# A change to a kernel

A Trainium2 kernel in Tile for eight cores. Each change is traced through the code before it is run; then its result is given, and at the end why.

## The inputs

From the reference program:

~~~python
D_MODEL = 1024
BATCH = 1
SEQ = 256
DEPTH = 1
HEAD_DIM = 64
SWA_Q_HEADS = 8
SWA_KV_HEADS = 2
SWA_GROUP = SWA_Q_HEADS // SWA_KV_HEADS
WINDOW = 128
FOX_HEADS = 8
Q_BLOCK = 128
N_EXPERTS = 32
TOP_K = 4
D_FF = D_MODEL
SWIGLU_LIMIT = 7.0
SWIGLU_ALPHA = 1.702
EXPERT_BLOCK = 256
LN_EPS = 1e-5
DEEPNORM_ALPHA = (2.0 * DEPTH) ** 0.25
DEEPNORM_BETA = (8.0 * DEPTH) ** -0.25
SWA_Q_W = SWA_Q_HEADS * HEAD_DIM
SWA_KV_W = SWA_KV_HEADS * HEAD_DIM
FOX_W = FOX_HEADS * HEAD_DIM
IN_SPLITS = (SWA_Q_W, SWA_KV_W, SWA_KV_W, FOX_W, FOX_W, FOX_W, FOX_HEADS, D_MODEL, D_MODEL)
IN_WIDTH = sum(IN_SPLITS)
kernel_name = 'hybrid_swa_sink_fox_moe_deepnorm'
_drawn_inputs = setup_float32
def setup_float32(seed: int = 0) -> dict:
    key = jax.random.key(0)
    ks = jax.random.split(key, 20)
    beta = DEEPNORM_BETA
    def dense(k, shape, fan_in, scale=1.0):
        return jax.random.normal(k, shape, jnp.float32) * (scale * fan_in ** -0.5)
    kin = jax.random.split(ks[0], len(IN_SPLITS))
    in_scales = (1.0, 1.0, beta, 1.0, 1.0, beta, 1.0, 1.0, 1.0)
    w_in = jnp.concatenate([dense(kin[i], (DEPTH, D_MODEL, w), D_MODEL, in_scales[i]) for i, w in enumerate(IN_SPLITS)], axis=-1)
    return {
        'x': jax.random.normal(ks[1], (BATCH, SEQ, D_MODEL), jnp.float32),
        'w_in': w_in,
        'b_forget': 2.0 + 4.0 * jax.random.uniform(ks[2], (DEPTH, FOX_HEADS), jnp.float32),
        'sink': 0.5 * jax.random.normal(ks[3], (DEPTH, SWA_KV_HEADS, SWA_GROUP), jnp.float32),
        'w_proj_swa': dense(ks[4], (DEPTH, SWA_Q_W, D_MODEL), SWA_Q_W, beta),
        'w_proj_fox': dense(ks[5], (DEPTH, FOX_W, D_MODEL), FOX_W, beta),
        'w_out': dense(ks[6], (DEPTH, D_MODEL, D_MODEL), D_MODEL, beta),
        'ln1_g': 1.0 + 0.02 * jax.random.normal(ks[7], (DEPTH, D_MODEL), jnp.float32),
        'ln1_b': 0.02 * jax.random.normal(ks[8], (DEPTH, D_MODEL), jnp.float32),
        'w_router': dense(ks[9], (DEPTH, D_MODEL, N_EXPERTS), D_MODEL),
        'b_router': 0.01 * jax.random.normal(ks[10], (DEPTH, N_EXPERTS), jnp.float32),
        'w_gate_up': dense(ks[11], (DEPTH, N_EXPERTS, D_MODEL, 2 * D_FF), D_MODEL, beta),
        'b_gate_up': 0.01 * jax.random.normal(ks[12], (DEPTH, N_EXPERTS, 2 * D_FF), jnp.float32),
        'w_down': dense(ks[13], (DEPTH, N_EXPERTS, D_FF, D_MODEL), D_FF, beta),
        'b_down': 0.01 * jax.random.normal(ks[14], (DEPTH, N_EXPERTS, D_MODEL), jnp.float32),
        'ln2_g': 1.0 + 0.02 * jax.random.normal(ks[15], (DEPTH, D_MODEL), jnp.float32),
        'ln2_b': 0.02 * jax.random.normal(ks[16], (DEPTH, D_MODEL), jnp.float32),
    }
def setup_float32(seed=0):
    import zlib
    import numpy as np
    out = dict(_drawn_inputs(seed))
    spreads = {}
    factors = {'b_forget': 41.224,
     'sink': 24.195,
     'b_router': 6.54,
     'b_gate_up': 26.253,
     'b_down': 8.0,
     'ln2_g': 8.11,
     'ln2_b': 8.14}
    for name, (base, spread) in spreads.items():
        noise = np.random.default_rng([zlib.crc32(name.encode()), seed]).standard_normal(out[name].shape)
        drawn = base * np.exp(spread * noise) if base else spread * noise
        out[name] = __import__('jax').numpy.asarray(drawn.astype(out[name].dtype))
    for name, factor in factors.items():
        out[name] = (out[name] * factor).astype(out[name].dtype)
    return out
def setup_inputs():
    return {k: jnp.asarray(v).astype(jnp.bfloat16) for k, v in setup_float32(0).items()}
~~~

## The kernel

This version passes the check below. Parts that the changes do not touch are left out, as marked.

~~~python
import numpy as np
from concourse import mybir
import concourse.bass as bass
BF = mybir.dt.bfloat16
F32 = mybir.dt.float32
I32 = mybir.dt.int32
OP = mybir.AluOpType
AF = mybir.ActivationFunctionType
AX = mybir.AxisListType
C8 = ("core_a", "core_b", "hbm")
GROUPS = [list(range(8))]
ALPHA = 2.0 ** 0.25
EPS = 1e-5
NEG = -1.0e30
CAP = 64
NCH = 25
NCH2 = 4
NA = 6
NB1 = 3
NB2 = 4
ORDER = [(0, 0), (0, 1), (1, 0), (0, 2), (1, 1), (0, 3), (1, 2), (1, 3)]
PAYW = 98
NG = 4
PIECES = [(0, 2), (2, 3), (3, 4)]
def input_shard_spec():
    return {
        "w_gate_up": (None, C8, None, None),
        "b_gate_up": (None, C8, None),
        "w_down": (None, C8, None, None),
        "b_down": (None, C8, None),
        "w_proj_swa": (None, None, C8),
        "w_proj_fox": (None, None, C8),
        "w_out": (None, None, C8),
    }
# ... lines 35 to 55 left out
def kernel(tc, ins, outs):
    nc = tc.nc
    V, S, T, P, Y = nc.vector, nc.scalar, nc.tensor, nc.gpsimd, nc.sync
# ... lines 59 to 72 left out
    ):
        spc = tc.sbuf_pool(name="sp", bufs=1)
        G1 = cp.tile([128, 8, 256], BF, name="G1")
        G2 = cp.tile([128, 8, 256], BF, name="G2")
        G3 = cp.tile([128, 8, 2, PAYW], F32, name="G3")
# ... lines 78 to 82 left out
        def exchange(i, dst, src, pattern="R p f -> S p R f", kind="repeat"):
            r = cc.sems[i]
            inc = cc.remote_dma_broadcast_einops(dst, src, remote_sem=r, **{kind: pattern})
            cc.wait_inc(r, inc, acquire=[dst])
        sp = spc.__enter__()
        def bank(name, dt=F32):
            n = 512 if dt == F32 else 1024
            return pp.tile([128, n], dt, name=name, tag="bank")
        flags = cp.tile([128, 16], F32, name="flags")
        xs = cp.tile([128, 2, 1024], BF, name="xs")
        xv = ins["x"][0].rearrange("(t p) d -> p t d", p=128)
        Y.dma_start(out=xs[:, 0, :], in_=xv[:, 0, :])
        S.dma_start(out=xs[:, 1, :], in_=xv[:, 1, :])
        wps = cp.tile([128, 4, 128], BF, name="wps")
        wpf = cp.tile([128, 4, 128], BF, name="wpf")
        S.dma_start(out=wps[:].rearrange("p (t i) n -> p t (i n)", i=2), in_=ins["w_proj_swa"][0].rearrange("(t p i) n -> p t (i n)", p=128, i=2))
        S.dma_start(out=wpf[:].rearrange("p (t i) n -> p t (i n)", i=2), in_=ins["w_proj_fox"][0].rearrange("(t p i) n -> p t (i n)", p=128, i=2))
        Y.dma_start(out=flags[:], in_=flags_d[bass.ds(pid, 1), :, :].rearrange("o p f -> (o p) f"))
        wkv = sp.tile([128, 8, 512], BF, name="wkv")
        wq = sp.tile([128, 8, 256], BF, name="wq")
        wf = sp.tile([128, 8, 4], BF, name="wf")
        wg = sp.tile([128, 8, 256], BF, name="wg")
        wv = w_in.rearrange("(k p) n -> p k n", p=128)
        Y.dma_start(out=wf[:], in_=wv[:, :, bass.ds(u * 4 + 2304, 4)])
        bfg = cp.tile([1, 4], BF, name="bfg")
        Y.dma_start(out=bfg[:], in_=ins["b_forget"][:, bass.ds(u * 4, 4)])
        snk = cp.tile([1, 4], BF, name="snk")
        Y.dma_start(out=snk[:], in_=ins["sink"][0, bass.ds(u, 1), :])
        for h in range(2):
            kk = slice(4 * h, 4 * h + 4)
            Y.dma_start(out=wkv[:, kk, 0:256], in_=wv[:, kk, bass.ds(k_off, 256)])
            Y.dma_start(out=wkv[:, kk, 256:512], in_=wv[:, kk, bass.ds(v_off, 256)])
        Y.dma_start(out=wq[:], in_=wv[:, :, bass.ds(q_off, 256)])
        Y.dma_start(out=wg[:, :, 0:128], in_=wv[:, :, bass.ds(pid * 128 + 2312, 128)])
        Y.dma_start(out=wg[:, :, 128:256], in_=wv[:, :, bass.ds(pid * 128 + 3336, 128)])
        wo = cp.tile([128, 8, 128], BF, name="wo")
        Y.dma_start(out=wo[:], in_=ins["w_out"][0].rearrange("(k p) n -> p k n", p=128))
        bt = cp.tile([128, 4, 128], BF, name="bt")
        bd = cp.tile([4, 1024], BF, name="bd")
        lnr = cp.tile([4, 4, 256], BF, name="lnr")
        plan = [(kind, e, k) for kind, e in ORDER for k in range(8 if kind == 0 else 4)]
        chunks = {}
        def load_chunk(i):
            kind, e, k = plan[i]
            if NCH <= i < NCH + NCH2:
                w = sp.tile([128, 2048], BF, name=f"w{i}", tag="wchunk2", bufs=NCH2)
            else:
                w = wp.tile([128, 2048], BF, name=f"w{i}", tag="wchunk", bufs=NCH)
            if kind == 0:
                d = Y.dma_start(out=w[:], in_=ins["w_gate_up"][0, e, k * 128:(k + 1) * 128, :])
            elif e == 3:
                src = ins["w_down"][0, e, :, k * 256:(k + 1) * 256].rearrange("(k p) n -> p k n", p=128)
                for h in range(2 if k == 3 else 1):
                    ks = slice(4 * h, 4 * h + 4) if k == 3 else slice(0, 8)
                    d = Y.dma_start(out=w[:].rearrange("p (k n) -> p k n", k=8)[:, ks, :], in_=src[:, ks, :])
            else:
                src = ins["w_down"][0, e, k * 256:(k + 1) * 256, :].rearrange("(i p) n -> p i n", p=128)
                d = Y.dma_start(out=w[:].rearrange("p (i n) -> p i n", i=2), in_=src)
            chunks[plan[i]] = w
            return d
        def load_chunks(n, after=None):
            for _ in range(n):
                if len(chunks) == 48:
                    return
                d = load_chunk(len(chunks))
                if after is not None:
                    tc.add_manual_dep(d.ins, after.ins.name, sync_dep, reason="leave the queues to the exchange")
        load_chunks(NA)
        wrk = cp.tile([128, 8, 32], BF, name="wrk")
        Y.dma_start(out=wrk[:], in_=ins["w_router"][0].rearrange("(p k) n -> p k n", k=8))
        gbk = cp.tile([128, 2, 8], BF, name="gbk")
        Y.dma_start(out=gbk[:, 0, :], in_=ins["ln1_g"][0].rearrange("(p k) -> p k", k=8))
        Y.dma_start(out=gbk[:, 1, :], in_=ins["ln1_b"][0].rearrange("(p k) -> p k", k=8))
        wro = cp.tile([128, 32], BF, name="wro")
        Y.dma_start(out=wro[:], in_=ins["w_router"][0, bass.ds(pid * 128, 128), :])
        gco = cp.tile([128, 1], BF, name="gco")
        Y.dma_start(out=gco[:], in_=ins["ln1_g"][0, bass.ds(pid * 128, 128)].unsqueeze(1))
        br = cp.tile([1, 32], BF, name="br")
        Y.dma_start(out=br[:], in_=ins["b_router"][:])
        gb1 = cp.tile([1, 2, 1024], BF, name="gb1")
        Y.dma_start(out=gb1[:, 0, :], in_=ins["ln1_g"][:])
        Y.dma_start(out=gb1[:, 1, :], in_=ins["ln1_b"][:])
        ALL = {mybir.EngineType.PE, mybir.EngineType.DVE, mybir.EngineType.Activation, mybir.EngineType.Pool}
        msm = tc.manual_schedule(engines=ALL)
        msm.__enter__()
        D0 = cp.tile([128, 256], F32, name="D0")
        P.iota(D0[:], pattern=[[-1, 256]], base=0, channel_multiplier=1, allow_small_or_imprecise_dtypes=True)
        ones = cp.tile([128, 128], BF, name="ones")
        V.memset(ones[:], 1.0)
        zer = cp.tile([128, 512], BF, name="zer")
        V.memset(zer[:], 0.0)
        dmy = cp.tile([128, 4], F32, name="dmy")
        V.memset(dmy[:], 1.0)
        S.activation(dmy[:, 0:1], dmy[:, 1:2], AF.Ln)
        S.activation(dmy[:, 0:1], dmy[:, 1:2], AF.Exp)
        ident = cp.tile([128, 128], BF, name="ident")
        V.tensor_scalar(ident[:], D0[:, 0:128], 0.0, None, OP.is_equal)
        triA = cp.tile([128, 256], F32, name="triA")
        V.tensor_scalar(triA[:], D0[:], 0.0, None, OP.is_le)
        jv = sp.tile([128, 4, 128], F32, name="jv")
        P.iota(jv[:], pattern=[[-1, 4], [0, 128]], base=0, channel_multiplier=1, allow_small_or_imprecise_dtypes=True)
        c3 = sp.tile([96, 256], BF, name="c3")
        P.memset(c3[:], 0.0)
        wup = bank("wup")
        for i in range(8):
            T.matmul(wup[:], ones[:], zer[:], start=True, stop=True)
        Dq = sp.tile([128, 256], F32, name="Dq")
        V.tensor_scalar(Dq[:], D0[:], flags[:, 5:6], None, OP.add)
        Mk = sp.tile([128, 256], F32, name="Mk")
        Mk2 = sp.tile([128, 256], F32, name="Mk2")
        V.tensor_scalar(Mk[:], Dq[:], 0.0, NEG, OP.is_lt, OP.mult)
        xT = sp.tile([128, 8, 256], BF, name="xT")
        for h in range(2):
            px = bank(f"px{h}", BF)
            for t in range(2):
                for kk in range(4):
                    k = 4 * h + kk
                    T.transpose(px[:, kk * 256 + t * 128: kk * 256 + (t + 1) * 128],
                                xs[:, t, k * 128:(k + 1) * 128], ident[:])
            (V.tensor_copy if h == 0 else S.copy)(out=xT[:, 4 * h:4 * h + 4, :].rearrange("p k t -> p (k t)"), in_=px[:])
        xTq = sp.tile([128, 8, 128], BF, name="xTq")
        P.tensor_copy(out=xTq[:], in_=xT[:, :, bass.ds((pid % 2) * 128, 128)])
        selK = sp.tile([128, 4, 128], BF, name="selK")
        sK2 = sp.tile([128, 4, 128], BF, name="sK2")
        pf = bank("pf")
        for t in range(2):
            for k in range(8):
                T.matmul(pf[:, t * 4:(t + 1) * 4], xT[:, k, t * 128:(t + 1) * 128], wf[:, k, :], start=(k == 0), stop=False)
            T.matmul(pf[:, t * 4:(t + 1) * 4], ones[0:1, :], bfg[:], start=False, stop=True)
        T.matmul(pf[:, 8:12], ones[0:1, :], snk[:], start=True, stop=True)
        kveff = sp.tile([128, 2, 512], BF, name="kveff")
        pk = [bank(f"pkv{t}") for t in range(2)]
# ... lines 215 to 218 left out
        zf = sp.tile([128, 12], F32, name="zf")
        V.tensor_copy(out=zf[:], in_=pf[:, 0:12])
        az = sp.tile([128, 8], F32, name="az")
        V.scalar_tensor_tensor(out=az[:], in0=zf[:, 0:8], scalar=-1.0, in1=zf[:, 0:8], op0=OP.mult, op1=OP.min)
        S.activation(az[:], az[:], AF.Exp)
        S.activation(az[:], az[:], AF.Ln, bias=1.0)
        V.tensor_scalar(Mk2[:], Dq[:], flags[:, 6:7], NEG, OP.is_ge, OP.mult)
        V.tensor_tensor(out=Mk[:], in0=Mk[:], in1=Mk2[:], op=OP.add)
        bias = sp.tile([128, 2, 2, 256], BF, name="bias")
        for j in range(4):
            V.scalar_tensor_tensor(out=bias[:, j % 2, j // 2, :], in0=Dq[:], scalar=flags[:, 8 + j:9 + j],
                                   in1=Mk[:], op0=OP.mult, op1=OP.add)
        V.tensor_scalar(selK[:], jv[:], 0.0, None, OP.is_equal)
        for sft in (32.0, 64.0):
            V.scalar_tensor_tensor(out=selK[:], in0=jv[:], scalar=sft, in1=selK[:], op0=OP.is_equal, op1=OP.add)
        lf = sp.tile([128, 2, 4], F32, name="lf")
        lff = lf[:].rearrange("p t j -> p (t j)")
        V.scalar_tensor_tensor(out=lff, in0=zf[:, 0:8], scalar=0.0, in1=az[:], op0=OP.min, op1=OP.subtract)
        V.tensor_scalar(lff, lff, flags[:, 4:5], None, OP.mult)
        crow = bank("crow")
        T.matmul(crow[0:4, 0:256], lf[:, 0, :], triA[:], start=True, stop=False)
        T.matmul(crow[0:4, 128:256], lf[:, 1, :], triA[:, 0:128], start=False, stop=True)
        nsk = sp.tile([128, 4], F32, name="nsk")
        V.tensor_scalar(nsk[:].rearrange("p (a b) -> p a b", a=2),
                        zf[:, 8:12].rearrange("p (b a) -> p a b", a=2), flags[:, 3:4], flags[:, 7:8], OP.mult, OP.add)
        V.tensor_scalar(nsk[:], nsk[:], -1.0, None, OP.mult)
        r1 = sp.tile([4, 256], F32, name="r1")
        md = sp.tile([4, 256], BF, name="md")
        V.tensor_copy(out=c3[0:4, :], in_=crow[0:4, 0:256])
        V.tensor_tensor(out=r1[:], in0=crow[0:4, 0:256], in1=c3[0:4, :], op=OP.subtract)
        V.tensor_copy(out=md[:], in_=r1[:])
        V.tensor_copy(out=c3[32:36, :], in_=md[:])
        V.tensor_tensor(out=c3[64:68, :], in0=r1[:], in1=md[:], op=OP.subtract)
# ... lines 252 to 255 left out
        for par in range(2):
            T.matmul(ps[par][:], ident[:], bias[:, par, :, :].rearrange("p a k -> p (a k)"), start=True, stop=False,
                     skip_group_check=True)
            for pr in range(2):
                T.matmul(ps[par][:, pr * 256:(pr + 1) * 256], selK[0:96, 2 * pr + par, :], c3[:], start=False, stop=False,
                         skip_group_check=True)
        qeff = sp.tile([128, 256], BF, name="qeff")
        for t in range(2):
            tmp = sp.tile([128, 2, 4, 64], F32, name=f"kvt{t}", tag="kvt", bufs=2)
            pk4 = pk[t][:].rearrange("p (c j d) -> p c j d", c=2, j=4)
            S.activation(tmp[:], pk4[:, :, 0:1, :].to_broadcast([128, 2, 4, 64]), AF.Copy, scale=flags[:, 3:4])
            V.scalar_tensor_tensor(out=kveff[:, t, :], in0=pk[t][:], scalar=flags[:, 2:3],
                                   in1=tmp[:].rearrange("p c j d -> p (c j d)"), op0=OP.mult, op1=OP.add)
        S.activation(qeff[:], pq[:, 0:256], AF.Copy, scale=0.125)
        pt = bank("pqkT", BF)
        for t in range(2):
            for pr in range(2):
                o = 256 + pr * 256 + t * 128
                T.transpose(pt[:, o:o + 128], kveff[:, t, pr * 128:(pr + 1) * 128], ident[:])
        for pr in range(2):
            T.transpose(pt[:, pr * 128:(pr + 1) * 128], qeff[:, pr * 128:(pr + 1) * 128], ident[:])
        qkT = sp.tile([128, 768], BF, name="qkT")
        V.tensor_copy(out=qkT[:], in_=pt[:, 0:768])
        mx = sp.tile([128, 4], F32, name="mx")
        nm = sp.tile([128, 4], F32, name="nm")
        pb = sp.tile([128, 4, 256], BF, name="pb")
        rs = sp.tile([128, 4], F32, name="rs")
        es = sp.tile([128, 4], F32, name="es")
# ... lines 284 to 288 left out
        for par in range(2):
# ... lines 290 to 292 left out
            for pr in range(2):
                j = 2 * par + pr
                S.activation(pb[:, j, :], ps[par][:, pr * 256:(pr + 1) * 256], AF.Exp, bias=nm[:, j:j + 1],
                             accum_out=rs[:, j:j + 1])
        V.tensor_tensor(out=es[:], in0=nm[:], in1=nsk[:], op=OP.subtract)
# ... lines 298 to 303 left out
        PT = sp.tile([128, 8, 128], BF, name="PT")
        pTs = []
        for par in range(2):
            pT = bank(f"pT{par}", BF)
            for jj in range(2):
                for kt in range(2):
                    o = (jj * 2 + kt) * 128
                    T.transpose(pT[:, o:o + 128], pb[:, 2 * par + jj, kt * 128:(kt + 1) * 128], ident[:])
            pTs.append(pT)
            V.tensor_copy(out=PT[:, 4 * par:4 * par + 4, :].rearrange("p a q -> p (a q)"), in_=pT[:, 0:512])
        V.tensor_tensor(out=rs[:], in0=rs[:], in1=es[:], op=OP.add)
        V.reciprocal(rs[:], rs[:])
        pav = [bank(f"pav{par}") for par in range(2)]
        att = sp.tile([128, 2, 2, 64], BF, name="att")
# ... lines 318 to 327 left out
        for pr in range(2):
            T.transpose(paT[:, pr * 128:(pr + 1) * 128], att[:].rearrange("p b a (d i) -> p i (b a d)", i=2)[:, pr, :], ident[:])
        attT = sp.tile([128, 256], BF, name="attT")
        a_done = V.tensor_copy(out=attT[:], in_=paT[:, 0:256])
        exchange(0, G1[:], attT[:])
        load_chunks(NB1, a_done)
        sg = sp.tile([128, 512], F32, name="sg")
        S.activation(sg[:], pg[:], AF.Sigmoid)
        S.activation(dmy[:, 0:1], sg[:, 0:1], AF.Exp)
        gbc = sp.tile([128, 2, 8, 128], BF, name="gbc")
        P.tensor_copy(out=gbc[:], in_=gbk[:].unsqueeze(3).to_broadcast([128, 2, 8, 128]))
        gcf = cp.tile([128, 1], F32, name="gcf")
        V.tensor_copy(out=gcf[:], in_=gco[:])
        gwr = cp.tile([128, 34], F32, name="gwr")
        V.memset(gwr[:], 1.0)
        V.tensor_scalar(gwr[:, 0:32], wro[:], gcf[:, 0:1], None, OP.mult)
        xTo = sp.tile([128, 256], F32, name="xTo")
        V.tensor_scalar(xTo[:].unsqueeze(1), xT[:, bass.ds(pid, 1), :], ALPHA, None, OP.mult)
        pcol = bank("pcol")
        for i in range(2):
            for k in range(8):
                T.matmul(pcol[:, i * 8 + k:i * 8 + k + 1], gb1[:, i, k * 128:(k + 1) * 128], ones[0:1, 0:1],
                         start=True, stop=True)
        gcol = cp.tile([128, 16], F32, name="gcol")
        V.tensor_copy(out=gcol[:], in_=pcol[:, 0:16])
        py = bank("py")
        for half, w in ((0, wps), (1, wpf)):
            for t in range(2):
                for pr in range(2):
                    R = 2 * (2 * half + t)
                    T.matmul(py[:, half * 256:(half + 1) * 256], w[:, 2 * t + pr, :],
                             G1[:, R:R + 2, pr * 128:(pr + 1) * 128],
                             start=(t == 0 and pr == 0), stop=(t == 1 and pr == 1))
        mx2 = sp.tile([128, 512], F32, name="mx2")
        V.tensor_tensor(out=mx2[:], in0=py[:], in1=sg[:], op=OP.mult)
        mixT = sp.tile([128, 256], BF, name="mixT")
        m_done = V.tensor_tensor(out=mixT[:], in0=mx2[:, 0:256], in1=mx2[:, 256:512], op=OP.add)
        exchange(1, G2[:], mixT[:])
        load_chunks(NB2, m_done)
        pc12 = bank("pc12")
        for i in range(2):
            for k in range(8):
                T.matmul(pc12[:, i * 32:(i + 1) * 32], gbc[:, i, k, :], wrk[:, k, :], start=(k == 0), stop=(k == 7 and i == 0))
        T.matmul(pc12[:, 32:64], ones[0:1, :], br[:], start=False, stop=True)
        C12 = cp.tile([128, 64], F32, name="C12")
        V.tensor_copy(out=C12[:], in_=pc12[:, 0:64])
        ustr = cp.tile([128, 128], BF, name="ustr")
        V.tensor_scalar(ustr[:], D0[:, 0:128], 0.0, None, OP.is_lt)
        mhalf = cp.tile([128, 2], F32, name="mhalf")
        P.memset(mhalf[:], -0.5)
        iot = cp.tile([128, 256], F32, name="iot")
        P.iota(iot[:], pattern=[[1, 256]], base=0, channel_multiplier=0, allow_small_or_imprecise_dtypes=True)
        mv4 = cp.tile([128, 32, 4], F32, name="mv4")
        P.iota(mv4[:], pattern=[[-4, 32], [0, 4]], base=0, channel_multiplier=1, allow_small_or_imprecise_dtypes=True)
        tv = cp.tile([128, 136], F32, name="tv")
        P.iota(tv[:], pattern=[[-1, 136]], base=8, channel_multiplier=4, allow_small_or_imprecise_dtypes=True)
        tv2 = cp.tile([128, 136], F32, name="tv2")
        P.iota(tv2[:], pattern=[[-1, 136]], base=8, channel_multiplier=8, allow_small_or_imprecise_dtypes=True)
        qv = cp.tile([4, 32, 4], F32, name="qv")
        P.iota(qv[:], pattern=[[0, 32], [-1, 4]], base=0, channel_multiplier=1, allow_small_or_imprecise_dtypes=True)
        selv = sp.tile([128, 512], F32, name="selv")
        P.iota(selv[:], pattern=[[-1, 8], [0, 64]], base=0, channel_multiplier=1, allow_small_or_imprecise_dtypes=True)
        selG = cp.tile([128, 512], BF, name="selG")
        V.tensor_scalar(selG[:], selv[:], 0.0, None, OP.is_equal)
        selU = cp.tile([128, 512], BF, name="selU")
        V.tensor_scalar(selU[:], selv[:], 8.0, None, OP.is_equal)
        P.memset(bt[:], 0.0)
        po = bank("po")
        for k in range(8):
            T.matmul(po[:, 0:256], wo[:, k, :], G2[:, k, :], start=(k == 0), stop=(k == 7))
        rT = sp.tile([128, 256], F32, name="rT")
        V.tensor_tensor(out=rT[:], in0=po[:, 0:256], in1=xTo[:], op=OP.add)
        rTb = sp.tile([128, 256], BF, name="rTb")
        S.copy(out=rTb[:], in_=rT[:])
        rsq = sp.tile([128, 256], F32, name="rsq")
        V.tensor_tensor(out=rsq[:], in0=rT[:], in1=rT[:], op=OP.mult)
        pay = sp.tile([128, 2, PAYW], F32, name="pay")
# ... lines 405 to 409 left out
        for t in range(2):
            T.transpose(prg[:, t * 128:(t + 1) * 128], rTb[:, t * 128:(t + 1) * 128], ident[:])
        for t in range(2):
            tt = slice(t * 128, (t + 1) * 128)
            T.matmul(pst1[:, t * 34 + 33:t * 34 + 34], rsq[:, tt], gwr[:, 33:34], start=True, stop=True)
        S.copy(out=pay[:, :, 0:64].bitcast(BF), in_=prg[:, 0:256].rearrange("p (t c) -> p t c", t=2))
        r_done = V.tensor_copy(out=pay[:, :, 64:PAYW], in_=pst1[:, 0:68].rearrange("p (t c) -> p t c", t=2))
        exchange(2, G3[:].rearrange("p r t c -> p r (t c)"), pay[:].rearrange("p t c -> p (t c)"))
        spc.__exit__(None, None, None)
        spc = tc.sbuf_pool(name="sp2", bufs=1, reuse_waits="tile")
        sp = spc.__enter__()
        d = Y.dma_start(out=bt[0:16, :, :], in_=ins["b_gate_up"][0].rearrange("e (m f) -> m e f", f=128))
        tc.add_manual_dep(d.ins, r_done.ins.name, sync_dep, reason="leave the queues to the exchange")
        Y.dma_start(out=bd[:], in_=ins["b_down"][0])
        for i, n in enumerate(("ln1_g", "ln1_b", "ln2_g", "ln2_b")):
            Y.dma_start(out=lnr[:, i, :], in_=ins[n][0].rearrange("(q f) -> q f", q=4))
        load_chunks(NCH + NCH2 - len(chunks), r_done)
        Ls = sp.tile([128, 2, 34], F32, name="Ls")
        V.reduce_sum(out=Ls[:], in_=G3[:, :, :, 64:PAYW].rearrange("p r t c -> p t c r"), axis=AX.X)
        nmean = sp.tile([128, 2], F32, name="nmean")
        V.tensor_scalar(nmean[:], Ls[:, :, 32], -1.0 / 1024, None, OP.mult)
        m2 = sp.tile([128, 2], F32, name="m2")
        V.tensor_tensor(out=m2[:], in0=nmean[:], in1=nmean[:], op=OP.mult)
        rstd = sp.tile([128, 2], F32, name="rstd")
        V.scalar_tensor_tensor(out=rstd[:], in0=Ls[:, :, 33], scalar=1.0 / 1024, in1=m2[:], op0=OP.mult, op1=OP.subtract)
        V.tensor_scalar(rstd[:], rstd[:], 0.0, EPS, OP.max, OP.add)
        P.tensor_tensor(out=rstd[:], in0=rstd[:], in1=mhalf[:], op=OP.pow)
        nmr = sp.tile([128, 2], F32, name="nmr")
        V.tensor_tensor(out=nmr[:], in0=nmean[:], in1=rstd[:], op=OP.mult)
        hn = sp.tile([128, 2, 1024], BF, name="hn")
        for t in range(2):
            S.activation(hn[:, t, :].rearrange("p (r c) -> p r c", r=8), G3[:, :, t, 0:64].bitcast(BF), AF.Identity,
                         bias=nmr[:, t:t + 1], scale=rstd[:, t:t + 1])
        lg = sp.tile([128, 2, 32], F32, name="lg")
        t8 = sp.tile([128, 2, 8], F32, name="t8")
        m4b = sp.tile([128, 2, 4], BF, name="m4b")
        for t in range(2):
            V.scalar_tensor_tensor(out=lg[:, t, :], in0=C12[:, 0:32], scalar=nmr[:, t:t + 1], in1=C12[:, 32:64],
                                   op0=OP.mult, op1=OP.add)
        for t in range(2):
            V.scalar_tensor_tensor(out=lg[:, t, :], in0=Ls[:, t, 0:32], scalar=rstd[:, t:t + 1], in1=lg[:, t, :],
                                   op0=OP.mult, op1=OP.add)
        for t in range(2):
            V.max(out=t8[:, t, :], in_=lg[:, t, :])
        for t in range(2):
            V.tensor_scalar(m4b[:, t, :], lg[:, t, bass.ds(pid * 4, 4)], t8[:, t, 3:4], None, OP.is_ge)
        pc = bank("pc")
        T.matmul(pc[:, 0:4], ustr[:], m4b[:, 0, :], start=True, stop=True)
        T.matmul(pc[:, 4:8], ones[:], m4b[:, 0, :], start=True, stop=False)
        T.matmul(pc[:, 4:8], ustr[:], m4b[:, 1, :], start=False, stop=True)
        T.matmul(pc[:, 8:12], ones[:], m4b[:, 0, :], start=True, stop=False)
        T.matmul(pc[:, 8:12], ones[:], m4b[:, 1, :], start=False, stop=True)
        ps4 = sp.tile([128, 2, 4], F32, name="ps4")
        m4f = sp.tile([128, 8], F32, name="m4f")
        V.tensor_scalar(m4f[:], m4b[:].rearrange("p t e -> p (t e)"), -1.0e4, 1.0e4, OP.mult, OP.add)
        V.tensor_tensor(out=ps4[:].rearrange("p t e -> p (t e)"), in0=pc[:, 0:8], in1=m4f[:], op=OP.add)
        oh = sp.tile([128, 2, 4, CAP], BF, name="oh")
        for t in range(2):
            V.tensor_tensor(out=oh[:, t, :, :], in0=iot[:, 0:CAP].unsqueeze(1).to_broadcast([128, 4, CAP]),
                            in1=ps4[:, t, :].unsqueeze(2).to_broadcast([128, 4, CAP]), op=OP.is_equal)
        cmax = sp.tile([128, 1], F32, name="cmax")
        cnti = sp.tile([128, 1], I32, name="cnti")
        xe = sp.tile([128, 8, 256], BF, name="xe")
        for h in range(4):
            pe = bank(f"pe{h}")
            for kk in range(2):
                k = 2 * h + kk
                for t in range(2):
                    T.matmul(pe[:, kk * 256:(kk + 1) * 256], hn[:, t, k * 128:(k + 1) * 128],
                             oh[:, t, :, :].rearrange("p e s -> p (e s)"), start=(t == 0), stop=(t == 1))
                if kk == 0:
                    V.tensor_scalar(xe[:, k, :], pe[:, 0:256], gcol[:, k:k + 1], gcol[:, 8 + k:9 + k], OP.mult, OP.add)
                else:
                    S.activation(xe[:, k, :], pe[:, 256:512], AF.Identity, bias=gcol[:, 8 + k:9 + k], scale=gcol[:, k:k + 1])
        msm.__exit__(None, None, None)
        V.reduce_max(out=cmax[:], in_=pc[:, 8:12], axis=AX.X)
        V.tensor_copy(out=cnti[:], in_=cmax[:])
        macc = sp.tile([128, 2, 1024], BF, name="macc")
        P.memset(macc[:], 0.0)
        nt = sp.tile([128, 2], F32, name="nt")
        gt = sp.tile([128, 2, 32], F32, name="gt")
        den = sp.tile([128, 2], F32, name="den")
        V.tensor_scalar(nt[:], t8[:, :, 0], -1.0, None, OP.mult)
        for t in range(2):
            S.activation(gt[:, t, :], lg[:, t, :], AF.Exp, bias=nt[:, t:t + 1])
        S.activation(dmy[:, 2:3], gt[:, 1, 0:1], AF.Sigmoid)
        for t in range(2):
            V.scalar_tensor_tensor(out=gt[:, t, :], in0=lg[:, t, :], scalar=t8[:, t, 3:4], in1=gt[:, t, :],
                                   op0=OP.is_ge, op1=OP.mult)
        V.reduce_sum(out=den[:], in_=gt[:], axis=AX.X)
        V.reciprocal(den[:], den[:])
        g4b = sp.tile([128, 2, 4], BF, name="g4b")
        V.tensor_tensor(out=g4b[:], in0=gt[:, :, bass.ds(pid * 4, 4)], in1=den[:].unsqueeze(2).to_broadcast([128, 2, 4]), op=OP.mult)
        ohg = sp.tile([128, 2, 4, CAP], BF, name="ohg")
        V.tensor_tensor(out=ohg[:].rearrange("p t e s -> p (t e) s"), in0=oh[:].rearrange("p t e s -> p (t e) s"),
                        in1=g4b[:].rearrange("p t e -> p (t e)").unsqueeze(2).to_broadcast([128, 8, CAP]), op=OP.mult)
        blk = cp.tile([128, 128], F32, name="blk")
        mv4f = mv4[:].rearrange("p m q -> p (m q)")
        V.tensor_scalar(blk[:], mv4f, 0.0, 1.0 / 1024, OP.is_ge, OP.mult)
        V.scalar_tensor_tensor(out=blk[:], in0=mv4f, scalar=3.5, in1=blk[:], op0=OP.is_lt, op1=OP.mult)
        own = cp.tile([128, 2, 136], BF, name="own")
        for t in range(2):
            V.tensor_scalar(own[:, t, :], tv[:], flags[:, 12 + t:13 + t], None, OP.is_equal)
        sums = cp.tile([128, 136], BF, name="sums")
        V.tensor_scalar(sums[:], tv2[:], 0.0, None, OP.is_equal)
        for r in range(1, 9):
            V.scalar_tensor_tensor(out=sums[:], in0=tv2[:], scalar=128.0 * r, in1=sums[:], op0=OP.is_equal, op1=OP.add)
        parts = [sp.tile([128, 2, (b - a) * 256], BF, name=f"part{i}") for i, (a, b) in enumerate(PIECES)]
        ats, sgs = {}, {}
        ysb = [sp.tile([128, 1024], BF, name=f"ysb{p}") for p in range(2)]
        acc = {}
        def gate_up(e):
            ga = bank(f"ga{e}")
            ua = bank(f"ua{e}")
            warm = bank("warm") if e == 3 else None
            T.matmul(ga[:], bt[:, e, :], selG[:], start=True, stop=False, skip_group_check=True)
            T.matmul(ua[:], bt[:, e, :], selU[:], start=True, stop=False, skip_group_check=True)
            for k in range(8):
                w = chunks[0, e, k]
                for m in range(16):
                    dst = ga if m < 8 else ua
                    mm = m % 8
                    T.matmul(dst[:, mm * 64:(mm + 1) * 64], w[:, m * 128:(m + 1) * 128], xe[:, k, e * 64:(e + 1) * 64],
                             start=False, stop=(k == 7), skip_group_check=True)
                if e == 3 and k in (4, 6):
                    begin(k // 2 - 2)
                elif e == 3 and k >= 3:
                    for _ in range(2):
                        T.matmul(warm[:], ident[:], zer[:], start=True, stop=True)
            us = sp.tile([128, 512], F32, name=f"us{e}", tag="us", bufs=1)
            S.copy(out=us[:], in_=ua[:])
            gs = sp.tile([128, 512], F32, name=f"gs{e}", tag="gs", bufs=1)
            V.tensor_scalar(gs[:], ga[:], 7.0, None, OP.min)
            sgm = sp.tile([128, 512], F32, name=f"sgm{e}", tag="sgm", bufs=1)
            S.activation(sgm[:], gs[:], AF.Sigmoid, scale=1.702)
            V.tensor_scalar(us[:], us[:], 7.0, -7.0, OP.min, OP.max)
            V.scalar_tensor_tensor(out=us[:], in0=us[:], scalar=1.0, in1=gs[:], op0=OP.add, op1=OP.mult)
            at = sp.tile([128, 512], BF, name=f"at{e}", tag="at", bufs=2)
            V.tensor_tensor(out=at[:], in0=us[:], in1=sgm[:], op=OP.mult)
            ats[e], sgs[e] = at, sgm
        def down(e):
            off = (e % 2) * 64
            ys, at = ysb[e // 2], ats[e]
            if e < 3:
# ... lines 554 to 561 left out
                V.tensor_copy(out=ys[off:off + 64, 0:512], in_=yp[0][off:off + 64, :])
                S.copy(out=ys[off:off + 64, 512:1024], in_=yp[1][off:off + 64, :])
                return
            for c in range(4):
                w = chunks[1, e, c]
                yq = bank(f"y3_{c}")
                for k in range(8):
                    if k == 4 and 0 < c < 3:
                        finish(c - 1)
                    T.matmul(yq[64:128, 0:256], at[:, k * 64:(k + 1) * 64], w[:, k * 256:(k + 1) * 256],
                             start=(k == 0), stop=(k == 7))
                S.copy(out=ys[64:128, c * 256:(c + 1) * 256], in_=yq[64:128, 0:256])
            finish(2)
            finish(3)
        def combine(lo, hi, pair):
            for t in range(2):
                T.matmul(acc[lo // 512][t][:, lo % 512:lo % 512 + hi - lo],
                         cw[:, pair, :].rearrange("s (p t) -> s t p", t=2)[:, t, :],
                         ysb[pair][:, lo:hi], start=False, stop=(pair == 1), skip_group_check=True)
        def begin(n):
            acc[n] = [bank(f"acc{n}{t}") for t in range(2)]
            for t in range(2):
                T.matmul(acc[n][t][:], g4T[:].rearrange("e (p t) -> e t p", t=2)[:, t, :],
                         bd[:, n * 512:(n + 1) * 512], start=True, stop=False, skip_group_check=True)
                T.matmul(acc[n][t][:], ident[:], macc[:, t, n * 512:(n + 1) * 512], start=False, stop=False,
                         skip_group_check=True)
            combine(n * 512, (n + 1) * 512, 0)
        def finish(q):
            combine(q * 256, (q + 1) * 256, 1)
            i = [q < b for a, b in PIECES].index(True)
            a, b = PIECES[i]
            h = (q % 2) * 256
            for t in range(2):
                (V.tensor_copy if t == 0 else S.copy)(out=parts[i][:, t, (q - a) * 256:(q - a + 1) * 256],
                                                      in_=acc[q // 2][t][:, h:h + 256])
            if q == b - 1:
                exchange(3 + i, rts[i], parts[i][:], "R (S p) t f -> S (R p) t f", "rearrange")
        def overflow():
            NX, H = 256 - CAP, (256 - CAP) // 2
# ... lines 601 to 608 left out
            psX = sp.tile([128, 2], F32, name="psX")
            gtX = sp.tile([128, 2], F32, name="gtX")
            btX = sp.tile([128, 128], BF, name="btX")
            ohX = sp.tile([128, 2, NX], BF, name="ohX")
            cwX = sp.tile([H, 2, 256], BF, name="cwX")
            gsX = sp.tile([128, NX], F32, name="gsX")
            sgX = sp.tile([128, NX], F32, name="sgX")
            usX = sp.tile([128, NX], F32, name="usX")
            with tc.For_i(0, 4) as e:
# ... lines 618 to 620 left out
                for t in range(2):
                    V.tensor_scalar(ohX[:, t, :], iot[:, CAP:256], psX[:, t:t + 1], None, OP.is_equal)
                for k in range(8):
                    px = bank(f"pxX{k}")
                    for t in range(2):
                        T.matmul(px[:, 0:NX], hn[:, t, k * 128:(k + 1) * 128], ohX[:, t, :], start=(t == 0), stop=(t == 1))
                    V.tensor_scalar(xeX[:, k, :], px[:, 0:NX], gcol[:, k:k + 1], gcol[:, 8 + k:9 + k], OP.mult, OP.add)
                for t in range(2):
                    V.tensor_scalar(ohX[:, t, :], ohX[:, t, :], gtX[:, t:t + 1], None, OP.mult)
                for h in range(2):
                    pcx = bank(f"pcX{h}", BF)
                    for t in range(2):
                        T.transpose(pcx[0:H, t * 128:(t + 1) * 128], ohX[:, t, h * H:(h + 1) * H], ident[:])
                    V.tensor_copy(out=cwX[:, h, :], in_=pcx[0:H, 0:256])
                for m in range(8):
# ... lines 636 to 639 left out
                    for g in range(2):
                        r = 8 * g + m
                        T.matmul(pg[g][:, 0:NX], btX[:], ident[:, r:r + 1].to_broadcast([128, NX]), start=True, stop=False)
                        for k in range(8):
                            T.matmul(pg[g][:, 0:NX], wX[:, g, k, :], xeX[:, k, :], start=False, stop=(k == 7))
                    V.tensor_scalar(gsX[:], pg[0][:, 0:NX], 7.0, None, OP.min)
                    S.activation(sgX[:], gsX[:], AF.Sigmoid, scale=1.702)
                    V.tensor_scalar(usX[:], pg[1][:, 0:NX], 7.0, -7.0, OP.min, OP.max)
                    V.scalar_tensor_tensor(out=usX[:], in0=usX[:], scalar=1.0, in1=gsX[:], op0=OP.add, op1=OP.mult)
                    V.tensor_tensor(out=atX[:, m, :], in0=usX[:], in1=sgX[:], op=OP.mult)
                py = {(h, n): bank(f"pyX{h}{n}") for h in range(2) for n in range(2)}
# ... lines 651 to 659 left out
                for t in range(2):
                    for n in range(2):
# ... lines 662 to 665 left out
                        ma = macc[:, t, n * 512:(n + 1) * 512]
                        V.tensor_tensor(out=ma, in0=pm[:], in1=ma, op=OP.add)
        longest = nc.values_load(cnti[0:1, 0:1], min_val=0, max_val=256)
        gate_up(0)
        pcb = bank("pcb", BF)
        for pr in range(2):
            for t in range(2):
                o = pr * 256 + t * 128
                T.transpose(pcb[:, o:o + 128], ohg[:, t, 2 * pr:2 * pr + 2, :].rearrange("p e s -> p (e s)"), ident[:])
        for t in range(2):
            T.transpose(pcb[0:4, 512 + t * 128:640 + t * 128], g4b[:, t, :], ident[:])
        cw = sp.tile([128, 2, 256], BF, name="cw")
        V.tensor_copy(out=cw[:].rearrange("p a t -> p (a t)"), in_=pcb[:, 0:512])
        g4T = cp.tile([4, 256], BF, name="g4T")
        V.tensor_copy(out=g4T[:], in_=pcb[0:4, 512:768])
        selQ = sp.tile([4, 32, 4], BF, name="selQ")
        V.tensor_scalar(selQ[:], qv[:], 0.0, None, OP.is_equal)
        lnq = sp.tile([128, 4, 256], F32, name="lnq")
        for i in range(2):
            plq = bank(f"plq{i}")
            T.matmul(plq[:], selQ[:].rearrange("p m q -> p (m q)"), lnr[:, 2 * i:2 * i + 2, :], start=True, stop=True)
            S.copy(out=lnq[:, 2 * i:2 * i + 2, :].rearrange("p i f -> p (i f)"), in_=plq[:])
        pres = bank("pres")
        for q in range(4):
            for t in range(2):
                T.matmul(pres[:, 0:256], own[:, t, 8 - q:136 - q], hn[:, t, q * 256:(q + 1) * 256],
                         start=(q == 0 and t == 0), stop=(q == 3 and t == 1))
        rsf = sp.tile([128, 256], F32, name="rsf")
        V.scalar_tensor_tensor(out=rsf[:], in0=pres[:, 0:256], scalar=ALPHA, in1=lnq[:, 0, :], op0=OP.mult, op1=OP.mult)
        res = sp.tile([128, 256], BF, name="res")
        V.scalar_tensor_tensor(out=res[:], in0=lnq[:, 1, :], scalar=ALPHA, in1=rsf[:], op0=OP.mult, op1=OP.add)
        load_chunks(48 - len(chunks))
        epsc = cp.tile([128, 1], F32, name="epsc")
        P.memset(epsc[:], EPS)
        fin = None
        for kind, e in ORDER[1:]:
            if (kind, e) == (1, 2):
                msm = tc.manual_schedule(engines={mybir.EngineType.PE, mybir.EngineType.DVE, mybir.EngineType.Activation})
                msm.__enter__()
            (gate_up if kind == 0 else down)(e)
            if (kind, e) == (0, 1):
                with tc.If(longest > CAP, preferred_fallthrough_block=False):
                    overflow()
            if (kind, e) == (0, 3):
                S.activation(dmy[:, 3:4], sgs[3][:, 0:1], AF.Sqrt)
        fin = bank("fin")
        T.matmul(fin[:, 0:256], ident[:], res[:], start=True, stop=False)
        for q in range(4):
            for t in range(2):
# ... lines 715 to 717 left out
                o = 8 - 4 * t - q
                T.matmul(fin[:, 0:256], sums[:, o:o + 128], r, start=False, stop=(q == 3 and t == 1))
        mv2 = sp.tile([128, 2], F32, name="mv2")
        xsq = sp.tile([128, 256], F32, name="xsq")
        S.activation(xsq[:], fin[:, 0:256], AF.Square, accum_out=mv2[:, 1:2])
        V.reduce_sum(out=mv2[:, 0:1], in_=fin[:, 0:256], axis=AX.X)
# ... lines 724 to 726 left out
        vr = sp.tile([128, 1], F32, name="vr")
        V.tensor_scalar(vr[:], ms[:, 0:1], ms[:, 0:1], ms[:, 1:2], OP.mult, OP.subtract)
        V.tensor_scalar(vr[:], vr[:], 0.0, None, OP.min)
        S.activation(vr[:], vr[:], AF.Sqrt, bias=epsc[:], scale=-1.0)
        yn = sp.tile([128, 256], F32, name="yn")
        V.scalar_tensor_tensor(out=yn[:], in0=fin[:, 0:256], scalar=ms[:, 0:1], in1=lnq[:, 2, :], op0=OP.subtract, op1=OP.mult)
        V.reciprocal(vr[:], vr[:])
        yo = sp.tile([128, 256], BF, name="yo")
        V.scalar_tensor_tensor(out=yo[:], in0=yn[:], scalar=vr[:], in1=lnq[:, 3, :], op0=OP.mult, op1=OP.add)
        msm.__exit__(None, None, None)
        ov = outs[0][0].rearrange("(r m) (q f) -> (m q) r f", r=8, q=4)
# ... lines 738 to 740 left out
        for h in range(NG):
            hs = slice(h * 128 // NG, (h + 1) * 128 // NG)
            (Y if h % 2 == 0 else S).dma_start(out=ov[hs, :, :], in_=G5[hs, :, :])
        ccm.__exit__(None, None, None)
        spc.__exit__(None, None, None)
~~~

## The check

Each version is built for the chip and then run in the instruction-level simulator with its race detector on. The run must end, and the outputs must be finite and agree with the reference within bounds. A version can fail by a data race, a semaphore race, a deadlock, NaN or inf, wrong values, a read of memory that it has not written, or a refusal by the build. The simulator fills memory that was never written with NaN and refuses most reads of bytes that still belong to an earlier tile. Tile gives a tile its slot at its first write; tiles of one tag take their slots in the order in which the code first writes them, while other ready work may be reordered; a deadlock over slots is found when the kernel is built.

## Change 1, to the kernel above

~~~diff
--- before.py
+++ after.py
@@ -424,6 +424,19 @@
         for i, n in enumerate(("ln1_g", "ln1_b", "ln2_g", "ln2_b")):
             Y.dma_start(out=lnr[:, i, :], in_=ins[n][0].rearrange("(q f) -> q f", q=4))
         load_chunks(NCH + NCH2 - len(chunks), r_done)
+        selQ = cp.tile([4, 32, 4], BF, name="selQ")
+        V.tensor_scalar(selQ[:], qv[:], 0.0, None, OP.is_equal)
+        lnq = cp.tile([128, 4, 256], F32, name="lnq")
+        for i in range(2):
+            plq = bank(f"plq{i}")
+            T.matmul(plq[:], selQ[:].rearrange("p m q -> p (m q)"), lnr[:, 2 * i:2 * i + 2, :], start=True, stop=True)
+            S.copy(out=lnq[:, 2 * i:2 * i + 2, :].rearrange("p i f -> p (i f)"), in_=plq[:])
+        own = cp.tile([128, 2, 136], BF, name="own")
+        for t in range(2):
+            V.tensor_scalar(own[:, t, :], tv[:], flags[:, 12 + t:13 + t], None, OP.is_equal)
+        warm = bank("warm")
+        for i in range(14):
+            T.matmul(warm[:], ones[:], zer[:], start=True, stop=True)
         Ls = sp.tile([128, 2, 34], F32, name="Ls")
         V.reduce_sum(out=Ls[:], in_=G3[:, :, :, 64:PAYW].rearrange("p r t c -> p t c r"), axis=AX.X)
         nmean = sp.tile([128, 2], F32, name="nmean")
@@ -467,21 +480,28 @@
         for t in range(2):
             V.tensor_tensor(out=oh[:, t, :, :], in0=iot[:, 0:CAP].unsqueeze(1).to_broadcast([128, 4, CAP]),
                             in1=ps4[:, t, :].unsqueeze(2).to_broadcast([128, 4, CAP]), op=OP.is_equal)
+        pres = bank("pres")
+        for q in range(4):
+            for t in range(2):
+                T.matmul(pres[:, 0:256], own[:, t, 8 - q:136 - q], hn[:, t, q * 256:(q + 1) * 256],
+                         start=(q == 0 and t == 0), stop=(q == 3 and t == 1))
         cmax = sp.tile([128, 1], F32, name="cmax")
         cnti = sp.tile([128, 1], I32, name="cnti")
         xe = sp.tile([128, 8, 256], BF, name="xe")
-        for h in range(4):
-            pe = bank(f"pe{h}")
-            for kk in range(2):
-                k = 2 * h + kk
-                for t in range(2):
-                    T.matmul(pe[:, kk * 256:(kk + 1) * 256], hn[:, t, k * 128:(k + 1) * 128],
-                             oh[:, t, :, :].rearrange("p e s -> p (e s)"), start=(t == 0), stop=(t == 1))
-                if kk == 0:
-                    V.tensor_scalar(xe[:, k, :], pe[:, 0:256], gcol[:, k:k + 1], gcol[:, 8 + k:9 + k], OP.mult, OP.add)
-                else:
-                    S.activation(xe[:, k, :], pe[:, 256:512], AF.Identity, bias=gcol[:, 8 + k:9 + k], scale=gcol[:, k:k + 1])
+        for k in range(8):
+            pe = bank(f"pe{k}")
+            for t in range(2):
+                T.matmul(pe[:, 0:256], hn[:, t, k * 128:(k + 1) * 128],
+                         oh[:, t, :, :].rearrange("p e s -> p (e s)"), start=(t == 0), stop=(t == 1))
+            if k % 2 == 0:
+                V.tensor_scalar(xe[:, k, :], pe[:, 0:256], gcol[:, k:k + 1], gcol[:, 8 + k:9 + k], OP.mult, OP.add)
+            else:
+                S.activation(xe[:, k, :], pe[:, 0:256], AF.Identity, bias=gcol[:, 8 + k:9 + k], scale=gcol[:, k:k + 1])
         msm.__exit__(None, None, None)
+        rsf = sp.tile([128, 256], F32, name="rsf")
+        V.scalar_tensor_tensor(out=rsf[:], in0=pres[:, 0:256], scalar=ALPHA, in1=lnq[:, 0, :], op0=OP.mult, op1=OP.mult)
+        res = sp.tile([128, 256], BF, name="res")
+        V.scalar_tensor_tensor(out=res[:], in0=lnq[:, 1, :], scalar=ALPHA, in1=rsf[:], op0=OP.mult, op1=OP.add)
         V.reduce_max(out=cmax[:], in_=pc[:, 8:12], axis=AX.X)
         V.tensor_copy(out=cnti[:], in_=cmax[:])
         macc = sp.tile([128, 2, 1024], BF, name="macc")
@@ -507,9 +527,6 @@
         mv4f = mv4[:].rearrange("p m q -> p (m q)")
         V.tensor_scalar(blk[:], mv4f, 0.0, 1.0 / 1024, OP.is_ge, OP.mult)
         V.scalar_tensor_tensor(out=blk[:], in0=mv4f, scalar=3.5, in1=blk[:], op0=OP.is_lt, op1=OP.mult)
-        own = cp.tile([128, 2, 136], BF, name="own")
-        for t in range(2):
-            V.tensor_scalar(own[:, t, :], tv[:], flags[:, 12 + t:13 + t], None, OP.is_equal)
         sums = cp.tile([128, 136], BF, name="sums")
         V.tensor_scalar(sums[:], tv2[:], 0.0, None, OP.is_equal)
         for r in range(1, 9):
@@ -521,7 +538,6 @@
         def gate_up(e):
             ga = bank(f"ga{e}")
             ua = bank(f"ua{e}")
-            warm = bank("warm") if e == 3 else None
             T.matmul(ga[:], bt[:, e, :], selG[:], start=True, stop=False, skip_group_check=True)
             T.matmul(ua[:], bt[:, e, :], selU[:], start=True, stop=False, skip_group_check=True)
             for k in range(8):
@@ -533,9 +549,6 @@
                              start=False, stop=(k == 7), skip_group_check=True)
                 if e == 3 and k in (4, 6):
                     begin(k // 2 - 2)
-                elif e == 3 and k >= 3:
-                    for _ in range(2):
-                        T.matmul(warm[:], ident[:], zer[:], start=True, stop=True)
             us = sp.tile([128, 512], F32, name=f"us{e}", tag="us", bufs=1)
             S.copy(out=us[:], in_=ua[:])
             gs = sp.tile([128, 512], F32, name=f"gs{e}", tag="gs", bufs=1)
@@ -678,22 +691,6 @@
         V.tensor_copy(out=cw[:].rearrange("p a t -> p (a t)"), in_=pcb[:, 0:512])
         g4T = cp.tile([4, 256], BF, name="g4T")
         V.tensor_copy(out=g4T[:], in_=pcb[0:4, 512:768])
-        selQ = sp.tile([4, 32, 4], BF, name="selQ")
-        V.tensor_scalar(selQ[:], qv[:], 0.0, None, OP.is_equal)
-        lnq = sp.tile([128, 4, 256], F32, name="lnq")
-        for i in range(2):
-            plq = bank(f"plq{i}")
-            T.matmul(plq[:], selQ[:].rearrange("p m q -> p (m q)"), lnr[:, 2 * i:2 * i + 2, :], start=True, stop=True)
-            S.copy(out=lnq[:, 2 * i:2 * i + 2, :].rearrange("p i f -> p (i f)"), in_=plq[:])
-        pres = bank("pres")
-        for q in range(4):
-            for t in range(2):
-                T.matmul(pres[:, 0:256], own[:, t, 8 - q:136 - q], hn[:, t, q * 256:(q + 1) * 256],
-                         start=(q == 0 and t == 0), stop=(q == 3 and t == 1))
-        rsf = sp.tile([128, 256], F32, name="rsf")
-        V.scalar_tensor_tensor(out=rsf[:], in0=pres[:, 0:256], scalar=ALPHA, in1=lnq[:, 0, :], op0=OP.mult, op1=OP.mult)
-        res = sp.tile([128, 256], BF, name="res")
-        V.scalar_tensor_tensor(out=res[:], in0=lnq[:, 1, :], scalar=ALPHA, in1=rsf[:], op0=OP.mult, op1=OP.add)
         load_chunks(48 - len(chunks))
         epsc = cp.tile([128, 1], F32, name="epsc")
         P.memset(epsc[:], EPS)
~~~

### Trace

1. The diff in order:
   - Hunk 1, after the `r_done`-gated `load_chunks`: `selQ` and `lnq` move from `sp` (pool sp2) to `cp`. The `plq0/1`, `own` and `selQ` work moves here. A new `warm` bank takes 14 matmuls of `ones` and `zer`.
   - Hunk 2: `pres` (8 matmuls) moves in before the `xe` loop. That loop changes from four banks with two halves each to eight banks `pe0..pe7`, with columns 0:256 of each. `rsf` and `res` now follow `msm.__exit__`.
   - Hunk 3: the old `own` goes.
   - Hunks 4 and 5: `warm` goes from `gate_up(3)`.
   - Hunk 6: the old `selQ`, `lnq`, `plq`, `pres`, `rsf` and `res` go.

2. Who writes the operands of hunk 1 before it reads them?
   - `selQ` reads `qv`, written by `P.iota(qv[:], ...)` before the exit of the first `sp`. `qv` is a `cp` tile and stays alive.
   - `own` reads `tv` (iota, `cp`) and `flags[:, 12 + t:13 + t]` (DMA at the start, 16 columns, so 12 and 13 exist).
   - `plq` reads `lnr`, whose four DMAs are written a few lines above, in `for i, n in enumerate(("ln1_g", ...))`. Tile tracks that write, so the matmul waits for the DMA.
   - `zer` and `ones` are `cp` tiles set early.
   - Every name is bound in Python before use, and `iot`, `gcol`, `oh` and `hn` keep their places. Nothing is read unwritten.

3. Operands.
   - `plq`: `selQ` viewed [4,128] is stationary and `lnr[:, 2i:2i+2, :]` is [4, 512] moving. The output is 512 fp32, exactly one 2 KiB bank.
   - `pres`: for q=0 the slice is 8:136, for q=1 it is 7:135, for q=3 it is 5:133. Each is 128 wide inside 136. The moving operand `hn[:, t, 768:1024]` for q=3 ends at 1024. One group, start at (0,0), stop at (3,1).
   - `pe{k}`: k=0 writes columns 0:256 with start at t=0 and stop at t=1. k=3 is read by ScalarE with `gcol[:, 3:4]` and `gcol[:, 11:12]`. k=7 uses `gcol[:, 7:8]` and `gcol[:, 15:16]`, inside 16 columns.
   - Even k goes to VectorE and odd k to ScalarE, the same assignment as kk=0 and kk=1 before. The mapping of k to `hn[:, t, k*128:...]` is unchanged, so `xe` has the same values.
   - GpSimd is given no PSUM operand.

4. Does splitting the banks or the `warm` writes let two engines collide in a bank? The Trainium skill's PSUM page says engines must be kept apart per bank and quadrant. Each `pe{k}` is its own tile of a whole bank (`n = 512` fp32), written by TensorE and then read by one engine, with a data dependency between. The old form had VectorE reading 0:256 while TensorE wrote 256:512 of the same bank; the new one is looser. `warm` has only TensorE as accessor, each matmul with `start=True`, so nothing depends on its contents.

5. Are bank slots a danger? Two banks now outlive the first manual schedule: `pc` (read by `V.reduce_max(out=cmax[:], in_=pc[:, 8:12])` after the exit) and `pres` (read by `rsf` after the exit). The pool's `bufs` is in lines not printed; PSUM has eight banks.
   - First-write order: plq0, plq1, warm, pc, pres, pe0 to pe7.
   - Under strict rotation over eight, pe6 would get the slot of `pc` (thirds: plq0=0, plq1=1, warm=2, pc=3, pres=4, pe0=5, pe1=6, pe2=7, pe3=0, pe4=1, pe5=2, pe6=3). VectorE's `xe` for k=6 would precede `reduce_max` if it kept the code's order there, and this would be a cycle.
   - Slots are instead taken from a free pool: a tile may take any released slot. The manual section at the end of the kernel bears this out. `acc00` is first written in `gate_up(3)` and released only after `finish(1)`, which stands at k=4 of c=2, after `y3_2`'s first matmul. Before the change the order ga3=0, ua3=1, warm=2, acc00=3, acc01=4, acc10=5, acc11=6, then two `yp` banks (indices 0 and 1 are printed) =7,0, y3_0=1, y3_1=2, y3_2=3 would make `y3_2` wait for `acc00` for ever under rotation. That version builds, so rotation is not the rule if eight buffers are given.
   - With a free pool, `pc` and `pres` hold two and six serve the `pe` tiles. plq0/plq1 free on `S.copy`, `warm` after its 14th matmul, pe0 on its VectorE read, pe1 on its ScalarE read. pe6 takes the first one freed. All those releases are inside the ordered section, ahead of what they serve.

6. Can the fixed order on PE, DVE, Activation and Pool hang on the new `plq` wait? `plq0` waits for `lnr`, whose DMAs stand in the code behind the `bt` DMA, which waits for `r_done`. `r_done` comes before these matmuls on VectorE. Chunks in the same stretch fill slots up to 29 (25 + 4) with no reuse; the four in sp2 wait for `r_done` and for tiles of the old `sp`, whose last users precede or are the send of `pay`. That send depends on nothing added. Other cores' arrival in `G3` also depends only on earlier work. No cycle.

7. Space. `lnq` is 4096 bytes and `selQ` 256 per partition, 4352 moved from sp2 to `cp`. `cp` lives beside both `sp` and sp2, so sp2's phase is unchanged and the first phase grows by 4352. That matters only if `sp` was the larger.
   - Printed `sp` tiles add to about 62.6 thousand bytes (`wkv` 8192, `wq`, `wg`, `xT`, `gbc` and the `kvt` pair 4096 each, the rest 2048 or less).
   - sp2 before: printed tiles about 62 thousand (four chunks 16384, `hn`, `xe`, `macc`, `parts`, `ysb` 4096 each, us/gs/sgm 6144, `lnq` 4096), plus `xeX`, `atX` and `wX`, about 3072, 3072 and 4096 by their use, near 72 thousand. Less 4352 it still exceeds `sp`. The maximum then does not grow. Allocation of `xeX`, `atX`, `wX` and lines 59 to 72 and 78 to 82 is not printed, so the limit itself cannot be totalled.

8. Removed blocks. Removing `warm` from `gate_up(3)` takes matmuls that only it read; no wait of another instruction went with them, and `begin(0)` and `begin(1)` still fire at k=4 and 6. The `if` stays valid without its `elif`. `own`, `lnq` and `res` are read later by `fin`, `yn` and `yo` under the same names. `lnq` in `cp` is never reused. `down` (lines 554 to 561) is partly left out; `warm` was local to `gate_up`, so it could not be read there.

9. `res`: `rsf` reads `pres` and `lnq[:, 0, :]`, then `res` adds `lnq[:, 1, :]` times ALPHA; formulas and dtypes are unchanged. One PSUM input per VectorE instruction, as the Trainium skill's PSUM page requires. Exchanges and their semaphores are untouched.

10. Weighing. No value, ordering or semaphore fault follows from the printed lines. The riskiest new access is the bank taken by pe6 while `pc` and `pres` are both held past the manual section. It is closed by the reads of pe0 and pe1 inside the loop, `V.tensor_scalar(xe[:, k, :], pe[:, 0:256], ...)` and its ScalarE twin, which free banks ahead of it. The remaining doubt is a build-time deadlock over slots, then space. The forecast is a pass.

Verdict before the run: it passes the check (chance of passing: 83 in 100).

### Result

The version was refused by the build.

~~~text
ValueError: Not enough space for pool "sp" with 61.125 kb per partition, max_allocated=0 in MemoryType.SB. There was 60.4375 kb per partition left
Pool allocated at kernel.py:98
~~~

## Trying a fix

The message is about the first pool, "sp": it needs 61.125 kb per partition, 62592 bytes, while 60.4375 kb, 61888 bytes, are left. It is 704 bytes short. No printed `sp` tile grew. The change declares `selQ` (32 x 4 x 2 = 256 bytes) and `lnq` (4 x 256 x 4 = 4096 bytes) with `cp.tile`, and `cp` lives beside "sp". Those 4352 bytes are 4.25 kb, so 64.6875 kb were left before, a slack of 3.5625 kb. Step 7 let sp2 shrink in compensation, but the limit that binds here is that of "sp". The repair keeps both tiles out of the first phase. Where they are now written, `sp` already names the pool "sp2", so `sp.tile` suffices; the early work keeps its place.

~~~diff
--- before.py
+++ after.py
@@ -425,7 +425,7 @@
             Y.dma_start(out=lnr[:, i, :], in_=ins[n][0].rearrange("(q f) -> q f", q=4))
         load_chunks(NCH + NCH2 - len(chunks), r_done)
-        selQ = cp.tile([4, 32, 4], BF, name="selQ")
+        selQ = sp.tile([4, 32, 4], BF, name="selQ")
         V.tensor_scalar(selQ[:], qv[:], 0.0, None, OP.is_equal)
-        lnq = cp.tile([128, 4, 256], F32, name="lnq")
+        lnq = sp.tile([128, 4, 256], F32, name="lnq")
         for i in range(2):
             plq = bank(f"plq{i}")
~~~

Both pools return to the printed tile totals they had before the change, so "sp" regains its 3.5625 kb of slack. The new risk is placement: `selQ` and `lnq` now come early in "sp2" and may wait for old "sp" tiles, but those uses stand earlier and the send of `pay` depends on nothing later. The refusal may have hidden a deadlock over banks with `pc` and `pres` held; six others serving the `pe` tiles make that unlikely. Chance of passing: 88 in 100.

The patched version passed the check.

The run confirms that the space fits again, and shows no fault in the moved work; the patched version was not run on a chip. The patch cures the fault and keeps the early work. It gives up the freedom from waits on old "sp" bytes that `cp` offered. Moving `lnq` alone should also fit, untested. The forecast's "six others" rests on a bank count in left-out lines.

## Why change 1 failed

The rule, borne out by the message and by the patch, which moves only these two tiles: a pool must fit in what the pools open beside it leave, and `cp` is charged in full, including tiles created after `spc.__exit__`. Before the change both lines were safe because `sp` there named the later pool "sp2", opened after the first was closed, so their bytes were never charged beside "sp".

On a chip. The build refuses this version, so no program exists and nothing reaches a chip.

The trace in hindsight. Step 7 went wrong. It found the 4352 bytes and the size of the first pool correctly, then closed on "The maximum then does not grow", taking sp2 to be the larger phase at "near 72 thousand". That is about 70 KiB, above the 64.6875 KiB that the passing kernel left, so if sp2 has the same room the sum is too high. Its printed tiles come to about 62 thousand; the rest was estimated. The sentence "That matters only if `sp` was the larger" is also false as it stands: a first phase smaller than sp2 by less than 4352 bytes would raise the maximum too, though the later comparison does subtract the 4352.

Step 7 also said the limit "cannot be totalled". It nearly can: about 208 KiB usable (the Trainium skill's SBUF page), minus `wp` at 25 × 4096 = 102400, minus about 43978 for the `cp` tiles printed before the change, minus 62592 for "sp", leaves about 4022 bytes. That is below 4352 before any unprinted tile or padding.

The conclusions of steps 4 to 6 on banks and waits meet no contradiction: the patched version keeps that code and passed the check. Two side remarks are false without bearing on the result. Step 4 has VectorE reading one half of the old bank while TensorE wrote the other, but Tile keeps two engines' accesses to one bank of a tile apart. Step 8 lists `own` among the tiles read by `fin`, `yn` and `yo`, but its printed reader is the `pres` matmul.

To carry over. When a tile moves from a phase pool into a pool that stays open across phases, add its bytes to every phase beside that pool, the earlier ones too, and total each phase against the usable SBUF in bytes.
